# Two-layer hybrid block: attention, LRU, Hyena and FFN over two streams

A Trainium2 kernel in Tile, and a series of changes to it. Each change is traced through the code, then its result is given.

The kernel runs two layers over a latent stream of 1024 tokens and a context stream of 256, mixing attention, a gated linear recurrence and a Hyena convolution before an FFN. Attention works in units of 256 queries and one head: attn_soft scores two blocks of 128 queries against key chunks of up to 512 in PSUM, VectorE tracks the negated row maximum, and ScalarE applies Exp with row sums. attn_turn transposes the weights on TensorE, and attn_out multiplies them by the values, divides by the row sums and stores to s.mix in DRAM. The loop in attention runs one unit ahead: attn_soft of unit i is written before finish of unit i - 1. Tiles rotate through tagged slots, and the semaphores are derived from the reads and writes of those tiles.

## The inputs

The reference program's inputs, by name, type and shape:

~~~text
x_prompt: float32 [1, 256, 1024]
x_sample: float32 [1, 1024, 1024]
cache_k: float32 [1, 2, 256, 2, 64]
cache_v: float32 [1, 2, 256, 2, 64]
state_lru: float32 [1, 2, 2, 256]
c: float32 [1, 1024]
c_ctx: float32 [1024]
w_mod: float32 [2, 1024, 6144]
b_mod: float32 [2, 6144]
norm1_w: float32 [2, 1024]
norm2_w: float32 [2, 1024]
w_in: float32 [2, 1024, 2048]
q_norm_w: float32 [2, 64]
k_norm_w: float32 [2, 64]
lru_conv_w: float32 [2, 4, 256]
lru_conv_b: float32 [2, 256]
lru_gate_w: float32 [2, 2, 2, 4, 64, 64]
lru_gate_b: float32 [2, 2, 2, 256]
lru_lambda: float32 [2, 2, 256]
hy_conv_w: float32 [2, 3, 768]
hy_filt_w1: float32 [2, 33, 64]
hy_filt_b1: float32 [2, 64]
hy_filt_w2: float32 [2, 64, 64]
hy_filt_b2: float32 [2, 64]
hy_filt_w3: float32 [2, 64, 1024]
hy_filt_b3: float32 [2, 1024]
hy_skip: float32 [2, 2, 256]
w_out: float32 [2, 1024, 1024]
ffn_w1: float32 [2, 1024, 2816]
ffn_w3: float32 [2, 1024, 2816]
ffn_w2: float32 [2, 2816, 1024]
~~~

## The kernel

This version passes the check below. Parts that the changes do not touch are left out, as marked.

~~~python
import math
from contextlib import ExitStack
import numpy as np
import concourse.bass as bass
import concourse.tile as tile
from concourse import mybir
from concourse._compat import with_exitstack
F32 = mybir.dt.float32
F32R = mybir.dt.float32r
I32 = mybir.dt.int32
AF = mybir.ActivationFunctionType
ALU = mybir.AluOpType
AX = mybir.AxisListType
PSUM = bass.MemoryType.PSUM
DRAM = bass.MemoryType.DRAM
D = 1024
DEPTH = 2
SEQ = 256
LAT = 1024
PAST = 256
D_IN = 2048
D_FF = 2816
NFF = D_FF // 128
EPS = 1e-6
WBUFS, SBUFS = 4, 3
PARI = 2
EOS = 4
FCS = (0, 1, 0, 1, 0, 1)
TCARGS = {"schedule_with_timeline_sim": True}
FT = 3
WG = (1, 2)
QT, PQ, PK = 3, 5, 3
BIG = 3.0e38
GROUPS = ((0, 1, 2, 3), (4,), (5, 6, 7))
XD = 4
TAPS = (8, 2)
FSC = 11
WMODS = ((3, 4, 5, 6, 7, 8, 9, 10), ())
MODS = (3, 1, 6, 2)
KTB, CMB = 1, 1
KPIECES = (4, 6, 0, 2)
KORDER = (4, 5, 6, 7, 0, 1, 2, 3)
PE, QX = 4, 2
MORDER = (6, 8, 4, 7, 9, 0, 5, 1, 10, 2, 11, 3, 12, 13, 14, 15)
PROWS = {}
def _rows():
    r = 0
    for name, n in (
        ("norm1_w", 8), ("norm2_w", 8), ("b_mod", 48), ("q_norm_w", 1), ("k_norm_w", 1),
        ("lru_conv_w", 8), ("lru_conv_b", 2), ("lru_gate_b", 8), ("lru_lambda", 4),
        ("hy_conv_w", 18), ("hy_skip", 4), ("state_lru", 4),
    ):
        PROWS[name] = r
        r += n
    return r
NROWS = _rows()
class Stream:
    pass
class Net:
    def __init__(self, ctx, tc, a):
        self.ctx, self.tc, self.nc, self.a = ctx, tc, tc.nc, a
    def pool(self, name, bufs=1, side=None, space=None, stack=None):
        kw = {}
        if side:
            kw["side"] = side
        if space is not None:
            kw["space"] = space
        return (stack or self.ctx).enter_context(self.tc.tile_pool(name=name, bufs=bufs, **kw))
    def setup(self):
# ... lines 70 to 77 left out
        self.ident = g.tile([128, 128], F32, name="ident")
        nc.sync.dma_start(self.ident, a["c_ident"])
        self.ones2 = g.tile([128, 4], F32, name="ones2")
        nc.sync.dma_start(self.ones2, a["c_ones"])
        self.lat, self.ctxs = Stream(), Stream()
        for s, n, t in ((self.lat, "l", LAT), (self.ctxs, "c", SEQ)):
            s.n, s.T, s.lat = n, t, n == "l"
            s.N = min(512, t)
            s.blks = [(i, s.N) for i in range(0, t, s.N)]
            s.h, s.x = {}, {}
            s.cond = 0 if s.lat else 1
            s.xd = [self.dp.tile([128, 8, s.N], F32, name=f"xd_{n}{i}") for i in range(len(s.blks))]
            s.pT = [self.dp.tile([D_IN, t], F32, name=f"pT_{n}{l}") for l in range(DEPTH)]
            nk = t + (PAST if n == "l" else 0)
            s.nk = nk
            s.qd = [self.dp.tile([8, 128, t], F32, name=f"qd_{n}{l}") for l in range(DEPTH)]
            s.kd = [self.dp.tile([128, 4, nk], F32, name=f"kd_{n}{l}") for l in range(DEPTH)]
            s.vd = [self.dp.tile([nk, 128], F32, name=f"vd_{n}{l}") for l in range(DEPTH)]
            s.fe = [self.dp.tile([2, t // 128, 128, 512], F32, name=f"fe_{n}{l}") for l in range(DEPTH)]
            s.mix = [self.dp.tile([D, t], F32, name=f"mix_{n}{l}") for l in range(DEPTH)]
            s.kf = [
                [self.dp.tile([s.T // 256, 128, 2, 512], F32, name=f"kf_{n}{l}{o}") for o in range(2)]
                for l in range(DEPTH)
            ]
        self.all = [(s, bi, b0, N) for s in (self.lat, self.ctxs) for bi, (b0, N) in enumerate(s.blks)]
        self.cols = [g.tile([128, NROWS], F32, name=f"cols{l}") for l in range(DEPTH)]
        self.modc = [g.tile([128, 2, 48], F32, name=f"modc{l}") for l in range(DEPTH)]
        self.nA = [[g.tile([128, 2, 8], F32, name=f"nA{l}_{j}") for j in range(2)] for l in range(DEPTH)]
    def ps_l(self, name, shape=(128, 512), tag="l"):
        if tag == "l":
            tag = "sosos"[self.turn % 5] if self.wide else "s"
            self.turn += 1
        return self.psl.tile(list(shape), F32, tag=tag, name=name, bufs={"s": 3, "o": 2, "n": 1}[tag])
    def ps_c(self, name, shape=(128, 512)):
        return self.psc.tile(list(shape), F32, tag="c", name=name)
    def ps(self, s, name, shape=(128, 512), tag="l"):
        return self.ps_l(name, shape, tag) if s.lat else self.ps_c(name, shape)
    def mm3(self, ps, wh, wl, xh, xl, first, last):
        mm = self.nc.tensor.matmul
        mm(ps, wh, xh, start=first, stop=False)
        mm(ps, wh, xl, start=False, stop=False)
        mm(ps, wl, xh, start=False, stop=last)
    def split(self, src, hi, lo, eng=None):
        nc = self.nc
        nc.scalar.activation(hi, src, AF.Copy)
        (eng or nc.vector).tensor_tensor(lo, src, hi.bitcast(F32), ALU.subtract)
    def rsqrt(self, pool, v, n, tag):
        nc = self.nc
        shp = [128, n]
        i1 = pool.tile(shp, I32, tag=tag + "i", name=tag + "i", bufs=2)
        nc.vector.tensor_scalar(i1, v.bitcast(I32), 1, None, ALU.logical_shift_right)
        i2 = pool.tile(shp, I32, tag=tag + "j", name=tag + "j", bufs=2)
        nc.vector.tensor_scalar(i2, i1, -1.0, float(0x5F3759DF), ALU.mult, ALU.add)
        r = i2.bitcast(F32)
        for k in range(3):
            t = pool.tile(shp, F32, tag=tag + "t", name=tag + "t", bufs=2)
            nc.vector.tensor_tensor(t, r, r, ALU.mult)
            nc.vector.scalar_tensor_tensor(t, t, -0.5, v, ALU.mult, ALU.mult)
            r2 = pool.tile(shp, F32, tag=f"{tag}r{k % 2}", name=f"{tag}r{k % 2}", bufs=2)
# ... lines 137 to 139 left out
    def params(self, l, pool, eng=None):
        nc, a = self.nc, self.a
        rows = pool.tile([128, 128], F32, tag="dec", name="prow")
        nc.vector.memset(rows, 0.0)
        def put(name, ap):
            r = PROWS[name]
            (eng or nc.sync).dma_start(rows[r:r + ap.shape[0], :ap.shape[1]], ap)
        for name in ("norm1_w", "norm2_w", "b_mod"):
            put(name, a[name][l].rearrange("(r p) -> r p", p=128))
# ... lines 149 to 160 left out
        ps = self.ps_c("pp", (128, 128))
        nc.tensor.transpose(ps, rows, self.ident)
        nc.vector.tensor_copy(self.cols[l], ps[:, :NROWS])
    def col(self, l, name, i=0, n=1):
        r = PROWS[name] + i
        return self.cols[l][:, r:r + n]
    def conds(self, pool):
        nc, a = self.nc, self.a
        cr = pool.tile([16, 128], F32, tag="h1", name="cr")
        nc.sync.dma_start(cr[0:8], a["c"][0].rearrange("(r p) -> r p", p=128))
        nc.sync.dma_start(cr[8:16], a["c_ctx"].rearrange("(r p) -> r p", p=128))
        ps = self.ps_c("cps", (128, 16))
        nc.tensor.transpose(ps, cr, self.ident[:16, :16])
        cc = pool.tile([128, 16], F32, name="cc")
        nc.vector.tensor_copy(cc, ps)
        th = pool.tile([128, 16], F32, name="cth")
        nc.scalar.activation(th, cc, AF.Tanh, scale=0.5)
        sc = pool.tile([128, 16], F32, name="csc")
        nc.vector.scalar_tensor_tensor(sc, th, 1.0, cc, ALU.add, ALU.mult)
        nc.vector.tensor_scalar(sc, sc, 0.5, None, ALU.mult)
        self.csf = self.gp.tile([128, 46], F32, name="csf")
# ... lines 182 to 184 left out
        self.md = [self.dp.tile([2, 4, 6144], F32, name=f"md{l}") for l in range(DEPTH)]
    def mods_mm(self, l, n, psf, tag="whl"):
# ... lines 187 to 189 left out
        for kk in range(8 // q):
            st = self.wp.tile([128, q, 512], F32, tag=tag, name="wst", bufs=WBUFS if tag == "whl" else SBUFS)
# ... lines 192 to 199 left out
    def mods_now(self, l, n):
        nc = self.nc
        ps = self.mods_mm(l, n, self.ps_c)
        row = self.rows([128, 512])
        nc.scalar.activation(row, ps, AF.Copy)
        pt = self.ps_l("mtp", (128, 4, 128), "n")
        for j in range(4):
            nc.tensor.transpose(pt[:, j], row[:, j * 128:(j + 1) * 128], self.ident)
        nc.vector.tensor_reduce(self.modc[l][:, :, 4 * n:4 * n + 4],
                                pt.rearrange("p j (k q) -> p q j k", k=4)[:, 0:2], AX.X, ALU.add)
    def mods(self, l, n, new, psf, wtag="whl"):
        nc = self.nc
        ps = self.mods_mm(l, n, psf, wtag)
        row = new([128, 512])
        nc.scalar.activation(row, ps, AF.Copy)
        for c in range(2):
            nc.sync.dma_start(self.md[l][c, :, n * 512:(n + 1) * 512], row[c:128:32])
        if n == 3:
            self.mods_fin(l, 0, 16, new, psf)
        elif n == 11:
            self.mods_fin(l, 16, 48, new, psf)
# ... lines 221 to 233 left out
    def mods_fin(self, l, r0, r1, new, psf):
        nc = self.nc
        n = r1 - r0
        mh = new([2 * n, 4, 128])
        for c in range(2):
            nc.sync.dma_start(mh[c * n:(c + 1) * n], self.md[l][c].rearrange("k (r p) -> r k p", p=128)[r0:r1])
        nc.vector.tensor_tensor(mh[:, 0:2], mh[:, 0:2], mh[:, 2:4], ALU.add)
        ms = self.gp.tile([2 * n, 128], F32, tag="mrs", name="mrs")
        nc.vector.tensor_tensor(ms, mh[:, 0], mh[:, 1], ALU.add)
        ps = psf("mtp", (128, 2 * n))
        nc.tensor.transpose(ps, ms, self.ident[:2 * n, :2 * n])
        self.mods_add(l, r0, r1, ps)
    def mod(self, l, s, i, m):
        return self.modc[l][:, s.cond, i * 8 + m:i * 8 + m + 1]
    def x_new(self, s, bi, xp, bufs=1):
        s.x[bi] = xp.tile([128, 8, s.N], F32, tag="x_" + s.n, name="x_" + s.n, bufs=bufs)
    def xs(self, s, bi, d):
        x = s.x[bi]
        return x[d // 4][:, d % 4] if isinstance(x, list) else x[:, d]
    def load_x(self, s, src, pool, xp, bi):
# ... lines 254 to 256 left out
        else:
            s.x[bi] = [self.wp.tile([128, 4, s.N], F32, tag="whl", name="xh", bufs=WBUFS) for _ in range(2)]
        for t in range(bi * s.N // 128, (bi + 1) * s.N // 128):
            o = t * 128 % s.N
            xr = self.wp.tile([128, D], F32, tag="wst", name="xr", bufs=SBUFS)
# ... lines 262 to 273 left out
    def store_y(self, s, bi, pool):
        nc = self.nc
        dst = self.a["y_sample" if s.lat else "y_prompt"]
        for t in range(s.N // 128):
            yr = pool.tile([128, D], F32, tag="gl", name="yr", bufs=3)
# ... lines 279 to 289 left out
    def ss_new(self, s, pool):
        return [pool.tile([128, 2, N], F32, tag="ss" + s.n, name="ss", bufs=len(s.blks)) for _, N in s.blks]
    def ss_add(self, s, pool, ss, xs, d, three=3):
        nc = self.nc
        if d < 2:
            nc.scalar.activation(ss[:, d], xs, AF.Square)
        else:
            if s.lat:
                sq = pool.tile(list(xs.shape), F32, tag=self.sq[0], name="sq", bufs=self.sq[1])
            else:
                sq = self.rows(list(xs.shape))
            nc.scalar.activation(sq, xs, AF.Square)
            h = 0 if d % three == 0 else 1
            (nc.gpsimd if h else nc.vector).tensor_tensor(ss[:, h], ss[:, h], sq, ALU.add)
    def h_new(self, s, bi, hp):
        s.h[bi] = []
        for j in range(2):
            p = hp[2] if not s.lat else hp[0] if bi == 0 and j == 1 else hp[1]
            s.h[bi].append(p.tile([128, 2, 4, s.N], F32R, tag=f"h{s.n}{bi}{j}", name="h"))
    def hk(self, s, bi, k):
        h = s.h[bi][k // 4]
        return h[:, 0, k % 4], h[:, 1, k % 4]
    def norm(self, s, l, j, bi, hp, tp):
# ... lines 313 to 322 left out
        v = tp.tile([128, 2 * nt], F32, tag="nv", name="nv")
# ... lines 324 to 330 left out
        for d in range(8):
            hh, hl = self.hk(s, bi, d)
            A, B = self.nA[l][j][:, s.cond, d:d + 1], self.mod(l, s, 3 * j, d)
            t = tp.tile([128, N], F32, tag="ft", name="nt", bufs=FT)
# ... lines 335 to 341 left out
    def wtile(self, src, shp=(8, 128), eng=None):
        nc = self.nc
        st = self.wp.tile([128, *shp], F32, tag="wst", name="wst", bufs=SBUFS)
        nc.sync.dma_start(st, src)
        w = self.wp.tile([128, 2, *shp], F32R, tag="whl", name="whl", bufs=WBUFS)
        self.split(st, w[:, 0], w[:, 1], eng or nc.gpsimd)
        return w
    def w_in_w(self, l, i, eng=None):
        m = MORDER[i]
        return self.wtile(self.a["w_in"][l][:, m * 128:(m + 1) * 128].rearrange("(k p) m -> p k m", p=128), eng=eng)
    def w_in(self, l, pool, fill):
# ... lines 353 to 355 left out
        for b0, N in self.lat.blks:
            self.rope[b0] = pool.tile([128, 2, N], F32, tag="cs", name="cs", bufs=2)
            nc.sync.dma_start(self.rope[b0], self.a["c_rope"][:, :, b0:b0 + N])
        n = WG[l]
        for g in [range(n)] + [[i] for i in range(n, 16)]:
# ... lines 361 to 365 left out
            for b in self.all:
                s, bi, b0, N = b
                for i, w in zip(g, ws):
# ... lines 369 to 372 left out
                    e = pool.tile([128, N], F32, tag="pe", name="pe", bufs=PE)
# ... lines 374 to 385 left out
    def w_out(self, l, hp, tp, xp):
# ... lines 387 to 389 left out
        for s, bi, b0, N in blks:
            self.h_new(s, bi, hp)
            mv = s.mix[l].rearrange("(k p) t -> p k t", p=128)
            for k0 in KPIECES:
                if s.lat and bi == 0 and k0 > 3:
                    st = self.wp.tile([128, 2, N], F32, tag="wst", name="mst", bufs=SBUFS)
                elif s.lat:
                    st = tp.tile([128, 2, N], F32, tag="gl", name="mst", bufs=3)
# ... lines 398 to 406 left out
        def one(m, w, s, bi, b0, N):
            ps = self.ps(s, "ops", (128, N))
            for i, k in enumerate(KORDER):
                self.mm3(ps, w[:, 0, k], w[:, 1, k], *self.hk(s, bi, k), i == 0, i == 7)
            xs = s.x[bi][:, m]
            nc.vector.scalar_tensor_tensor(xs, ps, self.mod(l, s, 2, m), xs, ALU.mult, ALU.add)
            self.ss_add(s, tp, s.ss[bi], xs, m)
# ... lines 414 to 421 left out
    def ffn(self, l, hp, pool, last, mods):
        nc, a = self.nc, self.a
        for c in range(NFF):
# ... lines 425 to 429 left out
            def up(s, bi, b0, N):
                gb = pool.tile([128, 2, N], F32R, tag="g" + s.n, name="g", bufs=3 if s.lat else 1)
# ... lines 432 to 440 left out
                t = pool.tile([128, N], F32, tag="ft", name="ft", bufs=FT)
# ... lines 442 to 462 left out
                def nx(s, bi, b0, N):
                    if last:
                        self.store_y(s, bi, pool)
                        return
                    self.norm(s, l + 1, 0, bi, hp, pool)
                    if s.lat:
                        nc.sync.dma_start(s.xd[bi], s.x[bi])
                order = ((up, l0), (up, cc), (down, l0), (nx, l0), (down, cc), (up, l1), (nx, cc), (down, l1), (nx, l1))
            for f, b in order:
                f(*b)
            if c < len(mods):
                self.mods(*mods[c], self.rows, self.ps_l)
    def head_norm(self, es, wc, pool):
# ... lines 476 to 479 left out
        for (s, bi, b0, n), e in es:
            sq = pool.tile([128, n], F32, tag="qt", name="qsq", bufs=QT)
            nc.scalar.activation(sq, e, AF.Square)
            for t in range(n // 128):
                nc.tensor.matmul(p1[:, c:c + 2], sq[:, t * 128:(t + 1) * 128], self.ones2[:, 2:4],
                                 start=True, stop=True)
                c += 2
        v = pool.tile([128, c], F32, tag="qv", name="qv", bufs=2)
# ... lines 488 to 490 left out
        for (s, bi, b0, n), e in es:
            p2 = self.ps_l("qp2", (128, n), "o")
            nt = n // 128
            rx = pool.tile([128, 2 * nt, 64], F32, tag="qt", name="qrx", bufs=QT)
            nc.scalar.activation(rx, r[:, c:c + 2 * nt].unsqueeze(2).to_broadcast([128, 2 * nt, 64]), AF.Copy)
            c += 2 * nt
            rx = rx.rearrange("p (t h) j -> p t (h j)", h=2)
            for t in range(nt):
                nc.tensor.matmul(p2[:, t * 128:(t + 1) * 128], rx[:, t], self.ident, start=True, stop=True)
            nc.vector.scalar_tensor_tensor(e, e, wc, p2, ALU.mult, ALU.mult)
            if s.lat:
                cs = self.rope[b0]
                sh = pool.tile([128, n], F32, tag="qt", name="qsh", bufs=QT)
                nc.vector.stream_shuffle(sh, e, [(i + 16) % 32 for i in range(32)])
                nc.gpsimd.tensor_tensor(sh, sh, cs[:, 1], ALU.mult)
                nc.vector.tensor_tensor(e, e, cs[:, 0], ALU.mult)
                nc.vector.tensor_tensor(e, e, sh, ALU.add)
            outs.append((s, b0, n, e))
        return outs
    def q_post(self, l, mt, es, pool):
        nc = self.nc
        wc = pool.tile([128, 1], F32, tag="qw", name="qw", bufs=2)
        nc.vector.tensor_scalar(wc, self.col(l, "q_norm_w"), 0.125, None, ALU.mult)
        for s, b0, n, qn in self.head_norm(es, wc, pool):
            for hd in range(2):
                qx = pool.tile([128, n], F32R, tag="qx", name="qx", bufs=QX)
                r = slice(64 * hd, 64 * hd + 64)
                o = slice(64 - 64 * hd, 128 - 64 * hd)
                nc.scalar.activation(qx[r], qn[r], AF.Copy)
                nc.vector.tensor_tensor(qx[o], qn[r], qx[r].bitcast(F32), ALU.subtract)
                nc.sync.dma_start(s.qd[l][2 * mt + hd, :, b0:b0 + n], qx.bitcast(F32))
    def k_store(self, s, l, kn, c0, n, pool):
        nc = self.nc
        for kv in range(2):
            r = slice(64 * kv, 64 * kv + 64)
            o = slice(64 - 64 * kv, 128 - 64 * kv)
            kh = pool.tile([128, n], F32R, tag="qx", name="kh", bufs=QX)
            kl = pool.tile([128, n], F32R, tag="qx", name="kl", bufs=QX)
            for dst in (r, o):
                nc.scalar.activation(kh[dst], kn[r], AF.Copy)
            for dst in (r, o):
                nc.vector.tensor_tensor(kl[dst], kn[r], kh[r].bitcast(F32), ALU.subtract)
            nc.sync.dma_start(s.kd[l][:, 2 * kv, c0:c0 + n], kh.bitcast(F32))
            nc.sync.dma_start(s.kd[l][:, 2 * kv + 1, c0:c0 + n], kl.bitcast(F32))
    def k_post(self, l, es, pool):
        nc, a = self.nc, self.a
        for s, b0, n, kn in self.head_norm(es, self.col(l, "k_norm_w"), pool):
            self.k_store(s, l, kn, b0 + s.nk - s.T, n, pool)
            if not s.lat:
                ps = self.ps(s, "kps", (128, 256))
                for t in range(2):
                    nc.tensor.transpose(ps[:, t * 128:(t + 1) * 128], kn[:, t * 128:(t + 1) * 128], self.ident)
                ko = pool.tile([128, 256], F32, tag="qt", name="ko", bufs=QT)
                nc.scalar.activation(ko, ps, AF.Copy)
                nc.sync.dma_start(a["new_k"][0, l].rearrange("(t p) h d -> p t (h d)", p=128),
                                  ko.rearrange("p (t c) -> p t c", t=2))
    def v_post(self, s, l, e, b0, n, pool):
        nc, a = self.nc, self.a
        nt = n // 128
        ps = self.ps(s, "vps", (128, nt, 128), "o")
        for t in range(nt):
            nc.tensor.transpose(ps[:, t], e[:, t * 128:(t + 1) * 128], self.ident)
        vt = pool.tile([128, nt, 128], F32, tag="qt", name="vt", bufs=QT)
        nc.scalar.activation(vt, ps, AF.Copy)
        r0 = b0 + s.nk - s.T
        nc.sync.dma_start(s.vd[l][r0:r0 + n].rearrange("(t p) c -> p t c", p=128), vt)
        if not s.lat:
            nc.sync.dma_start(a["new_v"][0, l].rearrange("(t p) h d -> p t (h d)", p=128), vt)
    def cache_prep(self, s, l, pool):
        nc, a = self.nc, self.a
        ck = pool.tile([128, 2, 128], F32, tag="qt", name="ck", bufs=QT)
        nc.sync.dma_start(ck, a["cache_k"][0, l].rearrange("(t p) h d -> p t (h d)", p=128))
        ps = self.ps(s, "ckp", (128, 256), "o")
        for t in range(2):
            nc.tensor.transpose(ps[:, t * 128:(t + 1) * 128], ck[:, t], self.ident)
        cks = pool.tile([128, 256], F32, tag="qt", name="cks", bufs=QT)
        nc.scalar.activation(cks, ps, AF.Copy)
        self.k_store(s, l, cks, 0, PAST, pool)
    def attention(self, s, l, pool, kp):
        nc, a = self.nc, self.a
        NK = s.nk
        nkt = NK // 128
        off = (NK - s.T) // 128
        kts, vxs = [], []
        for kv in range(2):
            kt = kp.tile([128, 2, NK], F32R, name=f"kt{kv}" + s.n)
            nc.sync.dma_start(kt.bitcast(F32), s.kd[l][:, 2 * kv:2 * kv + 2])
            vx = (pool if kv else kp).tile([128, nkt, 64], F32, name=f"vx{kv}" + s.n)
# ... lines 579 to 581 left out
            nc.sync.dma_start(vx[:, off:],
                              s.vd[l][off * 128:].rearrange("(t p) (h d) -> p t h d", p=128, h=2)[:, :, kv])
            kts.append(kt)
            vxs.append(vx)
        U = 256
        units = []
        for mt in range(4):
            for b0, n in s.blks:
                qs = [None, None]
                for q0 in range(0, n, U):
                    units += [(mt, b0, n, q0, hd, qs) for hd in range(2)]
        out = {}
        def finish(i):
            mt, b0, n, q0, hd, qs = units[i]
            out.setdefault((mt, b0, q0), []).append(self.attn_turn(s, pool, *done.pop(i)))
            if hd:
                self.attn_out(s, l, pool, vxs[mt // 2], out.pop((mt, b0, q0)), mt, b0 + q0)
        done = {}
        for i, (mt, b0, n, q0, hd, qs) in enumerate(units):
            if qs[hd] is None:
                qs[hd] = kp.tile([128, n], F32R, tag="qx", name="qx", bufs=4)
                nc.sync.dma_start(qs[hd].bitcast(F32), s.qd[l][2 * mt + hd, :, b0:b0 + n])
            done[i] = self.attn_soft(s, pool, kts[mt // 2], qs[hd], q0)
            if i:
                finish(i - 1)
        finish(len(units) - 1)
    def attn_soft(self, s, pool, kt, qx, q0):
        nc = self.nc
        NK = s.nk
        chunks = [(k0, min(512, NK - k0)) for k0 in range(0, NK, 512)]
        ls = pool.tile([128, 2], F32, tag="ls", name="ls", bufs=4)
        pq = []
        for t in range(2):
            ts = slice(q0 + t * 128, q0 + (t + 1) * 128)
            mn = pool.tile([128, len(chunks)], F32, tag="mn", name="mn", bufs=4)
            pt = pool.tile([128, NK], F32, tag="pq", name="pq", bufs=PQ if s.lat else 3)
            for c, (k0, kn) in enumerate(chunks):
                p = self.ps(s, "sps", (128, kn), "s")
                for h in range(2):
                    nc.tensor.matmul(p, qx[:, ts], kt[:, h, k0:k0 + kn], start=h == 0, stop=h == 1)
                nc.vector.tensor_scalar(pt[:, k0:k0 + kn], p, -1.0, mn[:, c - 1:c] if c else BIG, ALU.mult, ALU.min,
                                        accum_out=mn[:, c:c + 1])
            nc.scalar.activation(pt, pt, AF.Exp, bias=mn[:, len(chunks) - 1:], scale=-1.0, accum_out=ls[:, t:t + 1])
            pq.append(pt)
        return pq, ls
    def attn_turn(self, s, pool, pq, ls):
        nc = self.nc
        nkt = s.nk // 128
        pk = pool.tile([128, nkt, 2, 128], F32, tag="pk", name="pk", bufs=PK if s.lat else 2)
        for t0 in range(0, nkt, 2):
            ps = self.ps(s, "tps", (128, 2, 2, 128), "o")
            for k in range(2):
                for t in range(2):
                    nc.tensor.transpose(ps[:, k, t], pq[t][:, (t0 + k) * 128:(t0 + k + 1) * 128], self.ident)
            if t0 % 4 or t0 == 8:
                nc.vector.tensor_copy(pk[:, t0:t0 + 2], ps)
            else:
                nc.scalar.activation(pk[:, t0:t0 + 2], ps, AF.Copy)
        return pk, ls
    def attn_out(self, s, l, pool, vx, heads, mt, q0):
        nc = self.nc
        nkt = s.nk // 128
        U = 256
        rl = pool.tile([128, 2, 2], F32, tag="rl", name="rl", bufs=2)
        for hd, (pk, ls) in enumerate(heads):
            nc.vector.reciprocal(rl[:, hd], ls)
        ob = self.ps(s, "pvo", (128, 2, U), "n")
        for t in range(nkt):
            for hd, (pk, ls) in enumerate(heads):
                nc.tensor.matmul(ob[64 * hd:64 * hd + 64, 0], vx[:, t], pk[:, t].rearrange("p t q -> p (t q)"),
                                 start=t == 0, stop=t == nkt - 1)
        for t in range(2):
            for hd in range(2):
                nc.tensor.matmul(ob[64 * hd:64 * hd + 64, 1, t * 128:(t + 1) * 128],
                                 rl[:, hd, t:t + 1].to_broadcast([128, 64]), self.ident, start=True, stop=True)
        lt = pool.tile([128, U], F32, tag="lt", name="lt", bufs=2)
        ot = pool.tile([128, U], F32, tag="ot", name="ot", bufs=2)
        nc.scalar.activation(lt, ob[:, 1], AF.Copy)
        nc.vector.tensor_tensor(ot, ob[:, 0], lt, ALU.mult)
        nc.sync.dma_start(s.mix[l][mt * 128:(mt + 1) * 128, q0:q0 + U], ot)
    def dwconv(self, out, xp, wcols, T, bias=None, tmp=None):
        nc = self.nc
        if bias is None:
            nc.scalar.activation(out, xp[:, 0:T], AF.Copy, scale=wcols[0])
        else:
            nc.scalar.activation(out, xp[:, 0:T], AF.Identity, scale=wcols[0], bias=bias)
        if tmp is not None:
            nc.scalar.activation(tmp, xp[:, 1:T + 1], AF.Copy, scale=wcols[1])
            nc.gpsimd.tensor_tensor(out, out, tmp, ALU.add)
        for k in range(1 if tmp is None else 2, len(wcols)):
            nc.vector.scalar_tensor_tensor(out, xp[:, k:k + T], wcols[k], out, ALU.mult, ALU.add)
    def lru_consts(self):
        nc = self.nc
        t = {k: self.gp.tile([128, DEPTH, 4], F32, tag="sp" + k, name="sp" + k) for k in "abcdef"}
        for l in range(DEPTH):
            nc.scalar.activation(t["a"][:, l], self.col(l, "lru_lambda", 0, 4), AF.Abs)
            nc.vector.tensor_scalar(t["f"][:, l], self.col(l, "lru_lambda", 0, 4), -1.0, 0.0, ALU.mult, ALU.max)
        nc.scalar.activation(t["b"], t["a"], AF.Exp, scale=-1.0)
        nc.vector.tensor_scalar(t["c"], t["b"], 2.0, None, ALU.add)
        nc.vector.reciprocal(t["c"], t["c"])
        nc.vector.tensor_tensor(t["c"], t["b"], t["c"], ALU.mult)
        nc.vector.tensor_tensor(t["d"], t["c"], t["c"], ALU.mult)
# ... lines 684 to 688 left out
        sp = self.gp.tile([128, 2, DEPTH, 4], F32, name="sp2")
# ... lines 690 to 694 left out
        for l in range(DEPTH):
            gb = self.gp.tile([128, 8], F32, name=f"gb5_{l}")
            nc.vector.tensor_scalar(gb, self.col(l, "lru_gate_b", 0, 8), 0.5, None, ALU.mult)
            self.gb5.append(gb)
    def lru(self, s, l, pool):
        nc, a = self.nc, self.a
        T = s.T
        if s.lat:
            for ct in range(2):
                self.lru_pass(s, l, pool, (ct,))
        else:
            self.lru_pass(s, l, pool, (0, 1))
    def lru_pass(self, s, l, pool, cts):
        nc, a = self.nc, self.a
        T = s.T
        nd = 1 if s.lat else 4
        tiles = []
        for ct in cts:
            gw = pool.tile([128, 2, 2, 128], F32, tag="gw", name="gw")
            nc.gpsimd.memset(gw, 0.0)
            for b in range(2):
                nc.sync.dma_start(
                    gw[64 * b:64 * b + 64, :, :, 64 * b:64 * b + 64].rearrange("i d g j -> i (d g) j"),
                    a["lru_gate_w"][l, :, :, 2 * ct + b].rearrange("d g i j -> i (d g) j"))
            xp = pool.tile([128, T + 3], F32, tag=f"xp{ct % len(cts)}", name="xp", bufs=1)
# ... lines 720 to 722 left out
            xc = pool.tile([128, T], F32, tag=f"xc{ct % len(cts)}", name="xc", bufs=1)
            self.dwconv(xc, xp, [self.col(l, "lru_conv_w", 2 * k + ct) for k in range(4)], T,
                        self.col(l, "lru_conv_b", ct))
            tiles.append((gw, xp, xc))
        hs = {ct: [] for ct in cts}
        todo = [(ct, d) for ct in cts for d in range(2)]
        for g0 in range(0, len(todo), nd):
            grp = todo[g0:g0 + nd]
            su, u, r4, gx = (pool.tile([128, nd, T], F32, tag="l" + c, name="l" + c) for c in "abcd")
            for i, (ct, d) in enumerate(grp):
                gw, xp, xc = tiles[cts.index(ct)]
                s2 = self.sp2[l][:, 0, 2 * d + ct:2 * d + ct + 1]
                m4 = self.sp2[l][:, 1, 2 * d + ct:2 * d + ct + 1]
                for b0, N in s.blks:
                    bs = slice(b0, b0 + N)
                    for g in range(2):
                        ps = self.ps(s, "gps", (128, N), "n")
                        nc.tensor.matmul(ps, gw[:, d, g], xc[:, bs], start=True, stop=True)
                        dst = su[:, i, bs] if g == 0 else gx[:, i, bs]
                        c = d * 4 + g * 2 + ct
                        nc.scalar.activation(dst, ps, AF.Tanh, scale=0.5, bias=self.gb5[l][:, c:c + 1])
                nc.scalar.activation(u[:, i], su[:, i], AF.Tanh, scale=s2, bias=s2)
                nc.scalar.activation(r4[:, i], su[:, i], AF.Exp, scale=m4, bias=m4)
                nc.vector.scalar_tensor_tensor(gx[:, i], gx[:, i], 1.0, xc, ALU.add, ALU.mult)
            nc.vector.tensor_scalar(r4, r4, 1.0, None, ALU.add)
            nc.vector.scalar_tensor_tensor(su, u, 1.0, r4, ALU.add, ALU.mult)
            nc.vector.scalar_tensor_tensor(r4, su, -4.0, r4, ALU.add, ALU.mult)
            nc.scalar.activation(su, u, AF.Sqrt)
            nc.gpsimd.tensor_tensor(su, su, r4, ALU.mult)
            nc.vector.scalar_tensor_tensor(gx, gx, -0.25, su, ALU.mult, ALU.mult)
            nc.vector.tensor_scalar(r4, r4, -0.5, -1.0, ALU.mult, ALU.add)
            hg = None if s.lat else pool.tile([128, nd, T], F32, tag="lb", name="lh")
            for i, (ct, d) in enumerate(grp):
                h = pool.tile([128, T], F32, tag="lb" if d else "lh", name="lh") if s.lat else hg[:, i]
                sl = slice(None) if d == 0 else slice(None, None, -1)
                init = self.col(l, "state_lru", 2 * d + ct) if s.lat else 0.0
                nc.vector.tensor_tensor_scan(h[:, sl], r4[:, i, sl], gx[:, i, sl], init, ALU.mult, ALU.add)
                if not s.lat:
                    e = T - 1 if d == 0 else 0
                    nc.sync.dma_start(
                        a["new_state_lru"][0, l, d, ct * 128:(ct + 1) * 128].rearrange("(p o) -> p o", o=1),
                        h[:, e:e + 1])
                hs[ct].append(h)
        for ct in cts:
            xp, xc = tiles[cts.index(ct)][1:]
            gl = pool.tile([128, T], F32, tag="la" if s.lat else f"gl{ct}", name="gl")
# ... lines 769 to 771 left out
            nc.vector.tensor_scalar(t1, t1, 0.044715, 1.0, ALU.mult, ALU.add)
            nc.gpsimd.tensor_tensor(t1, t1, gl, ALU.mult)
            nc.scalar.activation(t1, t1, AF.Tanh, scale=math.sqrt(2 / math.pi))
            nc.vector.scalar_tensor_tensor(t1, t1, 1.0, gl, ALU.add, ALU.mult)
            nc.gpsimd.tensor_tensor(t2, hs[ct][0], hs[ct][1], ALU.add)
            nc.vector.scalar_tensor_tensor(t2, t1, 0.5, t2, ALU.mult, ALU.mult)
            nc.sync.dma_start(s.mix[l][512 + ct * 128:640 + ct * 128, :], t2)
    def sin(self, pool, dst, ps, bias, n, tag):
        nc = self.nc
        C1, C2 = 6.28125, 2 * math.pi - 6.28125
        M = 12582912.0
        x = pool.tile([64, n], F32, tag=tag + "x", name=tag + "x")
        nc.vector.tensor_scalar(x, ps, bias, None, ALU.add)
        k = pool.tile([64, n], F32, tag=tag + "k", name=tag + "k")
        nc.vector.tensor_scalar(k, x, 1 / (2 * math.pi), M, ALU.mult, ALU.add)
        nc.vector.tensor_scalar(k, k, -M, None, ALU.add)
        nc.vector.scalar_tensor_tensor(x, k, -C1, x, ALU.mult, ALU.add)
        nc.vector.scalar_tensor_tensor(x, k, -C2, x, ALU.mult, ALU.add)
        nc.vector.tensor_scalar(x, x, math.pi, -math.pi, ALU.min, ALU.max)
        nc.scalar.activation(dst, x, AF.Sin)
    def filt_taps(self, s, l, pool, tag):
        nc, a = self.nc, self.a
        T, N = s.T, s.N
        nt = T // 128
        z = pool.tile([33, T], F32, tag="h2", name="z")
        nc.sync.dma_start(z, a["c_z" + s.n])
        fb = pool.tile([64, 2], F32, tag="fb", name="fb")
        for i in range(2):
            nc.gpsimd.dma_start(fb[:, i:i + 1], a[f"hy_filt_b{i + 1}"][l].rearrange("(p o) -> p o", o=1))
        w1 = pool.tile([33, 64], F32, tag="fw1", name="fw1")
        nc.sync.dma_start(w1, a["hy_filt_w1"][l])
        w2 = pool.tile([64, 64], F32, tag="fw2", name="fw2")
        nc.sync.dma_start(w2, a["hy_filt_w2"][l])
        w3 = pool.tile([65, 1024], F32, tag="fw3", name="fw3")
        nc.sync.dma_start(w3[0:64], a["hy_filt_w3"][l])
        nc.sync.dma_start(w3[64:65], a["hy_filt_b3"][l:l + 1, :])
        h1 = pool.tile([64, T], F32, tag="h1", name="h1")
# ... lines 809 to 812 left out
        h2 = pool.tile([65, T], F32, tag="h2", name="h2")
# ... lines 814 to 818 left out
        for t in range(nt):
            yield
            dec = pool.tile([128, 256], F32, tag="dec", name="dec", bufs=1)
            nc.sync.dma_start(dec, a["c_dec" + s.n][t])
            b2 = pool.tile([128, 2, 256], F32, tag="b2", name="b2", bufs=2)
            e2 = pool.tile([128, 2, 2, 256], F32, tag="e2", name="e2", bufs=2)
# ... lines 825 to 837 left out
    def filt_spec_ctx(self, pool, tag):
        nc, a, s = self.nc, self.a, self.ctxs
        for c in range(2):
            eos = {}
            for l in range(DEPTH):
                for par in range(2):
                    eo = pool.tile([128, 512], F32, tag="eo", name="eo", bufs=4)
                    nc.sync.dma_start(eo, s.fe[l][c, par])
                    eos[l, par] = eo
            fc = pool.tile([128, 2, 128], F32, tag="fc", name="fc")
            nc.sync.dma_start(fc.rearrange("p c d -> p (c d)"), a["c_fcc"][0, c])
            for l in range(DEPTH):
                pss = {}
                for par in (1, 0):
# ... lines 852 to 854 left out
                    if par:
                        od = pool.tile([128, 512], F32, tag="od", name="od", bufs=1)
                        nc.scalar.activation(od, ps, AF.Copy)
                kt = pool.tile([128, 2, 512], F32, tag="kt", name="ktc", bufs=1)
# ... lines 859 to 864 left out
    def filt_spec_lat(self, pool, fp):
        nc, a, s = self.nc, self.a, self.lat
        for c in range(2):
            eos = {}
            for l in range(DEPTH):
                for par in range(2):
                    if l == par == c:
                        eo = fp.tile([128, 2, 4, 512], F32R, tag="eo0", name="eo")
                    else:
                        eo = pool.tile([128, 2, 4, 512], F32R, tag="eol", name="eo", bufs=4)
                    for i in range(4):
                        st = fp.tile([128, 512], F32, tag="eos", name="eos", bufs=EOS)
# ... lines 877 to 879 left out
            for mp in range(2):
                fcs = []
                for i in range(3):
                    fc = (pool if FCS[3 * mp + i] else fp).tile([128, 2, 4, 128], F32R, tag="fcl", name="fc", bufs=2)
                    nc.gpsimd.dma_start(fc.rearrange("p b c d -> p (b c d)"), a["c_fcl"][mp, c, i])
                    fcs.append(fc)
                def dot(fc, eo, i0, i1):
                    ps = self.ps_l("fp4")
                    for i in range(i0, i1):
                        self.mm3(ps, fc[:, 0, i], fc[:, 1, i], eo[:, 0, i], eo[:, 1, i], i == i0, i == i1 - 1)
                    return ps
                for l in range(DEPTH):
                    q = self.wp.tile([128, 3, 512], F32, tag="whl", name="fq", bufs=WBUFS)
# ... lines 893 to 897 left out
                    for k in range(2):
                        ov = dot(fcs[1 + k], eos[l, 1], 0, 4).rearrange("p (o c) -> p o c", o=2)
                        ev = q[:, 1 + k].rearrange("p (o c) -> p o c", o=2)
                        kt = self.wp.tile([128, 2, 512], F32, tag="wst", name="ktl", bufs=SBUFS)
# ... lines 902 to 905 left out
    def conv_fwd(self, s, l, o, ct, vt, w, pa, pb, pc):
        nc = self.nc
        T, H = s.T, s.T // 2
# ... lines 909 to 914 left out
        Q = H // 2
        X = pb.tile([128, nhl, nt, 2, 128], dt, tag=f"X{ct}", name="X")
        pm = pb.tile([128, 2, H], F32, tag="pm", name="pm", bufs=1)
# ... lines 918 to 932 left out
        DE = [pc.tile([128, nhl, nm, 256], dt, tag=f"DE{c}{ct}", name=f"DE{c}{ct}") for c in range(2)]
        for m in range(nm):
            kt = pb.tile([128, 2, 2, 128], F32, tag="kt", name="kt", bufs=KTB)
# ... lines 936 to 945 left out
            A, B = ps[:, 0], ps[:, 1, ::-1]
            for c, ops in enumerate((((A, 0), (B, 1)), ((B, 0), (A, 1)))):
                tt = [pb.tile([128, 2, 128], F32, tag=f"cm{i + 2 * c}", name="cm", bufs=CMB) for i in range(2)]
# ... lines 949 to 960 left out
    def conv_inv(self, s, l, o, ct, vt, w, DE, pa, fin):
        nc = self.nc
        T, H = s.T, s.T // 2
# ... lines 964 to 979 left out
        ms = pa.tile([128, H], F32, tag="y", name="ms", bufs=2)
        nc.scalar.activation(ms, pp[1], AF.Copy)
        y = pa.tile([128, T], F32, tag="y", name="y", bufs=2)
        P = pp[0]
# ... lines 984 to 989 left out
    def hyena_pre(self, s, l, pool, vp, xtag="hxp"):
        conv = self.hy_conv(s, l, pool, xtag)
        s.hv = [conv(0, ct, "hv", vp) for ct in range(2)]
    def hy_conv(self, s, l, pool, xtag="hxp"):
        nc = self.nc
        T = s.T
        def conv(j, ct, tag, op):
            i = 2 * j + ct
            xp = pool.tile([128, T + 2], F32, tag=xtag, name="hxp")
            nc.vector.memset(xp[:, 0:1], 0.0)
            nc.vector.memset(xp[:, T + 1:T + 2], 0.0)
            nc.sync.dma_start(xp[:, 1:T + 1], s.pT[l][1280 + i * 128:1408 + i * 128, :])
            out = op.tile([128, T], F32, tag=tag, name=tag, bufs=2)
            self.dwconv(out, xp, [self.col(l, "hy_conv_w", 6 * k + i) for k in range(3)], T,
                        tmp=op.tile([128, T], F32, tag="y", name="ht", bufs=2) if tag == "hx" and s.lat else None)
            return out
        return conv
    def hy_mats(self, s, pool):
        nc = self.nc
        H = s.T // 2
        w = []
        for m in range(H // 128):
            if s.lat:
                t = self.wp.tile([128, 2, 2, H], F32R, tag="whl", name="hw", bufs=WBUFS)
            else:
                t = pool.tile([128, 2, 1, H], F32, tag="cst", name="hw", bufs=1)
            (nc.gpsimd if s.lat else nc.sync).dma_start(t.rearrange("p a b c -> p (a b c)"), self.a["c_hw" + s.n][m])
            w.append(t)
        return w
    def hyena(self, s, l, pa, pb, pc):
# ... lines 1020 to 1022 left out
        def fin1(ct, y):
            nc.vector.tensor_tensor(v[ct], x[ct], y, ALU.mult)
        def fin2(ct, y):
            nc.vector.tensor_tensor(y, y, x[ct], ALU.mult)
            nc.sync.dma_start(s.mix[l][768 + ct * 128:896 + ct * 128, :], y)
        for o, fin in ((0, fin1), (1, fin2)):
            DE = [self.conv_fwd(s, l, o, ct, v[ct], w, pa, pb, pc) for ct in range(2)]
# ... lines 1030 to 1032 left out
def scoped(net, name, side):
    return net.tc.tile_pool(name=name, bufs=1, side=side)
@with_exitstack
def hybrid_kernel(ctx: ExitStack, tc: tile.TileContext, a: dict):
# ... lines 1037 to 1042 left out
    def rows(shp):
        return gp.tile(shp, F32, tag="mr", name="mrow", bufs=1)
    net.rows = rows
    todo = [(0, n) for n in range(4, 12)] + [(1, n) for n in range(12)]
    def some_mods(n, tag, wtag="whl"):
        for _ in range(min(n, len(todo))):
            net.mods(*todo.pop(0), rows, lambda nm, shp=(128, 512): net.ps_l(nm, shp, tag), wtag)
    def taps():
        for k in range(DEPTH):
            for s in (lat, cs):
                yield from net.filt_taps(s, k, pf, "o")
    def step(n):
        for _ in range(n):
            next(taps, None)
    flt = ExitStack()
    taps = taps()
    def fill(l, i):
        if l == 0 and i == PARI:
            net.params(1, pf)
            net.lru_consts()
        some_mods(WMODS[l].count(i), "n", "wst")
        if l == 0 and i < FSC:
            step(TAPS[1])
        if l == 0 and i == FSC:
            step(99)
            flt.close()
            with scoped(net, "fsc", "right") as p:
                net.filt_spec_ctx(p, "n")
# ... lines 1071 to 1092 left out
    def front(l, hp):
        with scoped(net, f"lt{l}", "left") as tp, scoped(net, f"lx{l}", "left") as xp:
            net.wide = True
            net.sq = ("sq", 2)
            lat.ss = net.ss_new(lat, tp)
            net.w_out(l - 1, hp, tp, xp)
            n = max(0, len(todo) - MODS[2] - MODS[3] - len(WMODS[1]))
            net.ffn(l - 1, hp, tp, l == DEPTH, todo[:n])
            del todo[:n]
    def lru_lat(l):
        with scoped(net, f"ll{l}", "right") as p, tc.high_priority(offset=6000 if l else 0):
            net.lru(lat, l, p)
    def pre(l, hvp, hq):
        with tc.high_priority(offset=6000 if l else 0):
            net.hyena_pre(lat, l, hq, hvp, "hxp" if l else "kt")
    def ctx_mix(l):
        with scoped(net, f"cm{l}", "right") as p:
            net.attention(cs, l, p, p)
        with scoped(net, f"cl{l}", "right") as p:
            net.lru(cs, l, p)
        with scoped(net, f"ch{l}", "right") as p:
            net.hyena_pre(cs, l, p, p)
            net.hyena(cs, l, p, p, p)
    def lat_mix(l, lks):
        with scoped(net, f"ya{l}", "left") as pa:
            lk = lks.enter_context(scoped(net, f"lk{l}", "right"))
            with scoped(net, f"yc{l}", "left") as pc:
                net.wide = True
                net.hyena(lat, l, pa, pc, pc)
                some_mods(MODS[0] if l == 0 else MODS[2], "n", "wst")
            with scoped(net, f"la{l}", "left") as p:
                net.attention(lat, l, p, lk)
                some_mods(MODS[1] if l == 0 else MODS[3], "n")
# ... lines 1126 to 1159 left out
def _r12(x):
    m, e = np.frexp(x.astype(np.float64))
    return np.ldexp(np.rint(m * 4096.0) / 4096.0, e).astype(np.float32)
def _hl(x):
    x32 = x.astype(np.float32)
    hi = _r12(x32)
    lo = _r12((x - hi.astype(np.float64)).astype(np.float32))
    return np.stack([hi, lo])
def _consts():
# ... lines 1169 to 1185 left out
    for n, L in (("l", LAT), ("c", SEQ)):
        f32 = np.float32
        H = L // 2
# ... lines 1189 to 1219 left out
_INS = ['x_prompt', 'x_sample', 'cache_k', 'cache_v', 'state_lru', 'c', 'c_ctx', 'w_mod', 'b_mod', 'norm1_w',
# ... lines 1221 to 1223 left out
_OUTS = [('y_prompt', (1, SEQ, D)), ('y_sample', (1, LAT, D)), ('new_k', (1, DEPTH, SEQ, 2, 64)),
         ('new_v', (1, DEPTH, SEQ, 2, 64)), ('new_state_lru', (1, DEPTH, 2, 256))]
def kernel(**inputs):
# ... lines 1227 to 1232 left out
    for name, v in given.items():
        arrays[f"in_{name}_dram"] = v
        args[name] = nc.dram_tensor(f"in_{name}_dram", v.shape, mybir.dt.from_np(v.dtype), kind="ExternalInput").ap()
    for name, shape in _OUTS:
        args[name] = nc.dram_tensor(f"out_{name}_dram", shape, F32, kind="ExternalOutput").ap()
# ... lines 1238 to 1242 left out
~~~

## The check

Each version is built for the chip and then run in the instruction-level simulator with its race detector on. The run must end, and the outputs must be finite and agree with the reference within bounds. A version can fail by a data race (a PSUM bank conflict among them), a semaphore race, a deadlock, NaN or inf, wrong values, a read of memory that it has not written, or a refusal by the build. The simulator fills memory that was never written with NaN and refuses most reads of bytes that still belong to an earlier tile. Tile gives a tile its slot at its first write; tiles of one tag take their slots in the order in which the code first writes them, while other ready work may be reordered; a deadlock over slots is found when the kernel is built.

## Change 1, to the kernel above

This one passes the check and is taken as given; a later change starts from it.

~~~diff
--- before.py
+++ after.py
@@ -29,7 +29,7 @@
 TCARGS = {"schedule_with_timeline_sim": True}
 FT = 3
 WG = (1, 2)
-QT, PQ, PK = 3, 5, 3
+QT, PQ, PK = 3, 6, 3
 BIG = 3.0e38
 GROUPS = ((0, 1, 2, 3), (4,), (5, 6, 7))
 XD = 4
~~~

## Change 2, to the kernel above

~~~diff
--- before.py
+++ after.py
@@ -29,8 +29,7 @@
 TCARGS = {"schedule_with_timeline_sim": True}
 FT = 3
 WG = (1, 2)
-QT, PQ, PK = 3, 5, 3
-BIG = 3.0e38
+QT, PQ, PK = 3, 4, 3
 GROUPS = ((0, 1, 2, 3), (4,), (5, 6, 7))
 XD = 4
 TAPS = (8, 2)
@@ -609,19 +608,23 @@
         nc = self.nc
         NK = s.nk
         chunks = [(k0, min(512, NK - k0)) for k0 in range(0, NK, 512)]
-        ls = pool.tile([128, 2], F32, tag="ls", name="ls", bufs=4)
+        ls = pool.tile([128, 2, len(chunks)], F32, tag="ls", name="ls", bufs=4)
         pq = []
         for t in range(2):
             ts = slice(q0 + t * 128, q0 + (t + 1) * 128)
-            mn = pool.tile([128, len(chunks)], F32, tag="mn", name="mn", bufs=4)
-            pt = pool.tile([128, NK], F32, tag="pq", name="pq", bufs=PQ if s.lat else 3)
+            mx = pool.tile([128, len(chunks)], F32, tag="mx", name="mx", bufs=4)
+            ps = []
             for c, (k0, kn) in enumerate(chunks):
                 p = self.ps(s, "sps", (128, kn), "s")
                 for h in range(2):
                     nc.tensor.matmul(p, qx[:, ts], kt[:, h, k0:k0 + kn], start=h == 0, stop=h == 1)
-                nc.vector.tensor_scalar(pt[:, k0:k0 + kn], p, -1.0, mn[:, c - 1:c] if c else BIG, ALU.mult, ALU.min,
-                                        accum_out=mn[:, c:c + 1])
-            nc.scalar.activation(pt, pt, AF.Exp, bias=mn[:, len(chunks) - 1:], scale=-1.0, accum_out=ls[:, t:t + 1])
+                nc.vector.tensor_reduce(mx[:, c:c + 1], p, AX.X, ALU.max)
+                ps.append(p)
+            mn = pool.tile([128, 1], F32, tag="mn", name="mn", bufs=4)
+            nc.vector.tensor_reduce(mn, mx, AX.X, ALU.max, negate=True)
+            pt = pool.tile([128, NK], F32, tag="pq", name="pq", bufs=PQ if s.lat else 3)
+            for c, (k0, kn) in enumerate(chunks):
+                nc.scalar.activation(pt[:, k0:k0 + kn], ps[c], AF.Exp, bias=mn, accum_out=ls[:, t, c:c + 1])
             pq.append(pt)
         return pq, ls
     def attn_turn(self, s, pool, pq, ls):
@@ -644,7 +647,11 @@
         U = 256
         rl = pool.tile([128, 2, 2], F32, tag="rl", name="rl", bufs=2)
         for hd, (pk, ls) in enumerate(heads):
-            nc.vector.reciprocal(rl[:, hd], ls)
+            if ls.shape[2] > 1:
+                nc.vector.tensor_reduce(rl[:, hd], ls, AX.X, ALU.add)
+            else:
+                nc.vector.tensor_copy(rl[:, hd], ls[:, :, 0])
+        nc.vector.reciprocal(rl, rl)
         ob = self.ps(s, "pvo", (128, 2, U), "n")
         for t in range(nkt):
             for hd, (pk, ls) in enumerate(heads):
~~~

The change makes attn_soft take chunk maxima, apply Exp straight from the PSUM score tiles and keep per-chunk sums in ls, with PQ at 4. Two things are to be checked: whether all score tiles of a row block can stay live in the slots of tag "s" until Exp reads them, and whether rl in attn_out gets the reciprocal of each row's full sum over chunks.

For the latent stream NK is 1024 + 256 = 1280, so `chunks` holds 512, 512 and 256. Each score tile takes at most 2 KiB, one bank, and ps_l gives tag "s" three slots. Within one t the code writes three tiles, reduces each into mx, reduces mx into mn, then runs three Exp reads of `ps[c]`. No fourth "s" tile is first written in between, so the three stay live; the next t's first tile needs one slot, which the Exp of chunk 0 frees. That Exp also needs a pq slot. attn_soft of unit i + 1 precedes finish(i), so 2 + 2 = 4 tiles are held, exactly PQ. The context stream has one chunk and needs one score tile; its three pq slots and their order of use are those of the kernel above.

mn is the negated maximum over all of mx, and each Exp leaves its chunk's sum in `ls[:, t, c:c+1]`. `nc.vector.tensor_reduce(rl[:, hd], ls, AX.X, ALU.add)` folds [128, 2, 3] into [128, 2]; the context copies its only column. `nc.vector.reciprocal(rl, rl)` follows the loop over both heads, so `rl[:, hd, t:t + 1]` is the reciprocal of a full row sum.

Verdict: it passes the check.

Result: the version passed the check.

## Change 3, on top of change 1

~~~diff
--- before.py
+++ after.py
@@ -612,7 +612,7 @@
         ls = pool.tile([128, 2], F32, tag="ls", name="ls", bufs=4)
         pq = []
         for t in range(2):
-            ts = slice(q0 + t * 128, q0 + (t + 1) * 128)
+            ts = slice(t * 128, (t + 1) * 128)
             mn = pool.tile([128, len(chunks)], F32, tag="mn", name="mn", bufs=4)
             pt = pool.tile([128, NK], F32, tag="pq", name="pq", bufs=PQ if s.lat else 3)
             for c, (k0, kn) in enumerate(chunks):
@@ -645,16 +645,17 @@
         rl = pool.tile([128, 2, 2], F32, tag="rl", name="rl", bufs=2)
         for hd, (pk, ls) in enumerate(heads):
             nc.vector.reciprocal(rl[:, hd], ls)
+        rw = pool.tile([128, 2, 2, 64], F32, tag="rw", name="rw", bufs=1)
+        nc.gpsimd.tensor_copy(rw.rearrange("p t h c -> p h t c"), rl.unsqueeze(3).to_broadcast([128, 2, 2, 64]))
         ob = self.ps(s, "pvo", (128, 2, U), "n")
-        for t in range(nkt):
+        for t in range(nkt - 1, -1, -1):
             for hd, (pk, ls) in enumerate(heads):
                 nc.tensor.matmul(ob[64 * hd:64 * hd + 64, 0], vx[:, t], pk[:, t].rearrange("p t q -> p (t q)"),
-                                 start=t == 0, stop=t == nkt - 1)
+                                 start=t == nkt - 1, stop=t == 0)
         for t in range(2):
-            for hd in range(2):
-                nc.tensor.matmul(ob[64 * hd:64 * hd + 64, 1, t * 128:(t + 1) * 128],
-                                 rl[:, hd, t:t + 1].to_broadcast([128, 64]), self.ident, start=True, stop=True)
-        lt = pool.tile([128, U], F32, tag="lt", name="lt", bufs=2)
+            nc.tensor.matmul(ob[:, 1, t * 128:(t + 1) * 128], rw[:, t].rearrange("p h c -> p (h c)"), self.ident,
+                             start=True, stop=True)
+        lt = pool.tile([128, U], F32, tag="lt", name="lt", bufs=1)
         ot = pool.tile([128, U], F32, tag="ot", name="ot", bufs=2)
         nc.scalar.activation(lt, ob[:, 1], AF.Copy)
         nc.vector.tensor_tensor(ot, ob[:, 0], lt, ALU.mult)
~~~

The change drops q0 from ts, reverses the key-tile order in attn_out, and broadcasts the reciprocals through a new tile rw with lt cut to one buffer. Two things are to be checked: whether rw puts each head's reciprocals on the partitions of ob that hold that head, and whether ts selects from qx the queries of the unit's own q0.

rl is indexed [query, hd, t]. The GpSimd copy writes rw through "p t h c -> p h t c", so rw[q, t, h, c] is rl[q, h, t] for 64 values of c. `rw[:, t].rearrange("p h c -> p (h c)")` has 128 columns, and a matmul computes lhsT.T @ rhs, as the Trainium skill's page "TensorE: Matmul & The Clock Gate" states. With the identity, partition 64 * h + c of ob receives head h's reciprocals, matching `ob[64 * hd:64 * hd + 64, 0]`. The reversed loop moves start and stop with it, so each sum still opens once and closes once.

A latent block has n = 512 columns, and `range(0, n, U)` with U = 256 gives q0 = 0 and 256. Both units share the qx held in qs, loaded as columns b0 to b0 + 511. With `ts = slice(t * 128, (t + 1) * 128)`, the unit with q0 = 256 scores columns 0 to 255 of qx instead of 256 to 511. attn_out still stores at b0 + q0, so s.mix columns 256 to 511 and 768 to 1023 of the attention rows hold other queries' results. The context has only q0 = 0; y_sample is wrong.

Verdict: it gives wrong values.

Result: the version gave wrong values.

~~~text
output 0 (1, 256, 1024): relative error 2.103e-06 (under 2e-2 is asked for); farthest at (0, 148, 415): 15.04830265045166 for 15.048238754272461
output 1 (1, 1024, 1024): relative error 9.309e-01 (under 2e-2 is asked for); farthest at (0, 801, 993): -23.369792938232422 for 18.105430603027344
output 2 (1, 2, 256, 2, 64): relative error 1.203e-06 (under 2e-2 is asked for); farthest at (0, 1, 174, 0, 22): 0.3608986735343933 for 0.36088988184928894
output 3 (1, 2, 256, 2, 64): relative error 1.169e-06 (under 2e-2 is asked for); farthest at (0, 1, 85, 1, 9): -1.7613979578018188 for -1.7613898515701294
output 4 (1, 2, 2, 256): relative error 1.715e-06 (under 2e-2 is asked for); farthest at (0, 1, 0, 218): 3.190173387527466 for 3.190194606781006
~~~

## Change 4, to the kernel above

~~~diff
--- before.py
+++ after.py
@@ -612,7 +612,7 @@
         ls = pool.tile([128, 2], F32, tag="ls", name="ls", bufs=4)
         pq = []
         for t in range(2):
-            ts = slice(q0 + t * 128, q0 + (t + 1) * 128)
+            ts = slice(t * 128, (t + 1) * 128)
             mn = pool.tile([128, len(chunks)], F32, tag="mn", name="mn", bufs=4)
             pt = pool.tile([128, NK], F32, tag="pq", name="pq", bufs=PQ if s.lat else 3)
             for c, (k0, kn) in enumerate(chunks):
~~~

The change drops q0 from the slice ts in attn_soft, so the query columns are taken from qx at t * 128 alone. Two things are to be checked: whether those columns of qx, as attention loads and shares it across units, are the unit's own queries, and whether the s.mix columns that attn_out writes at b0 + q0 belong to the queries scored.

In attention, each pair of mt and block makes one list `qs = [None, None]`, and every unit of that block carries it. The first unit of a head loads qx as [128, n] from `s.qd[l][2 * mt + hd, :, b0:b0 + n]`; later units reuse it. For the latent stream n is min(512, 1024) = 512, and `range(0, n, U)` with U = 256 yields q0 = 0 and 256. The new `ts = slice(t * 128, (t + 1) * 128)` covers columns 0 to 255 for either q0. A unit with q0 = 256 owns columns 256 to 511, so it scores the wrong queries.

attn_out receives `b0 + q0` and stores 256 columns there. For b0 = 0 and 512 with q0 = 256 these are columns 256 to 511 and 768 to 1023 of s.mix, and they receive the attention of queries 0 to 255 and 512 to 767. The maxima and sums come from the same scores, so the values are finite and normalised, but half of the latent tokens carry another token's attention into w_out. The context has n = 256 and only q0 = 0, so it is unaffected; y_sample is wrong.

Verdict: it gives wrong values.

Result: the version gave wrong values.

~~~text
output 0 (1, 256, 1024): relative error 2.103e-06 (under 2e-2 is asked for); farthest at (0, 14, 611): 3.9419918060302734 for 3.941927909851074
output 1 (1, 1024, 1024): relative error 9.309e-01 (under 2e-2 is asked for); farthest at (0, 801, 993): -23.369787216186523 for 18.105430603027344
output 2 (1, 2, 256, 2, 64): relative error 1.202e-06 (under 2e-2 is asked for); farthest at (0, 1, 174, 0, 22): 0.36089858412742615 for 0.36088988184928894
output 3 (1, 2, 256, 2, 64): relative error 1.170e-06 (under 2e-2 is asked for); farthest at (0, 1, 85, 1, 9): -1.7613978385925293 for -1.7613898515701294
output 4 (1, 2, 2, 256): relative error 1.703e-06 (under 2e-2 is asked for); farthest at (0, 1, 0, 218): 3.190173864364624 for 3.190194606781006
~~~
